# One gated-recurrence, convolution and mixture-of-experts layer step over 288 tokens

A Trainium2 kernel in Tile, and a series of changes to it. Each change is traced through the code, then its result is given.

The kernel normalises 288 tokens, projects them to a convolution branch and eight recurrent heads, projects both back into `acc`, and routes every token to two of 32 experts. Experts run in pairs of 64 rows each: `gather` collects tokens from `h2` by one-hot matmuls, gate and up matmuls fill two `att` banks, and the down projection is scattered back into `acc` by further matmuls. Expert weights arrive on the sync queue into a 14-entry `ring` of 2048-column slots. The last pair's first seven gate tiles are loaded ahead of conditional overflow blocks, which load through a separate `xring` of four `xb` and three `raw` entries. Semaphores and slot releases are generated from the traced accesses, and `issue_after` adds scheduling edges on one engine only.

## The inputs

The reference program's inputs, by name, type and shape:

~~~text
x_prompt: float32 [1, 256, 2048]
x_sample: float32 [8, 4, 2048]
state_conv: float32 [1, 8, 30, 1024]
state_hgrn: float32 [1, 8, 8, 128, 128]
norm_mix: float32 [1, 2048]
w_in: float32 [1, 2048, 6144]
w_dw: float32 [1, 31, 1024]
b_dw: float32 [1, 1024]
ln_conv_g: float32 [1, 1024]
ln_conv_b: float32 [1, 1024]
lb_logits: float32 [2, 1024]
hgrn_norm_g: float32 [1, 128]
w_out: float32 [1, 2048, 2048]
norm_ffn: float32 [1, 2048]
w_router_group: float32 [1, 2048, 4]
b_router_group: float32 [1, 4]
w_router_expert: float32 [1, 2048, 32]
b_router_expert: float32 [1, 32]
w_exp_gate: float32 [1, 32, 2048, 512]
w_exp_up: float32 [1, 32, 2048, 512]
w_exp_down: float32 [1, 32, 512, 2048]
norm_final: float32 [2048]
~~~

## The kernel

This version passes the check below.

~~~python
from contextlib import ExitStack, nullcontext
import numpy as np
import concourse.bass as bass
import concourse.tile as tile
from concourse import mybir
from concourse._compat import with_exitstack
F32 = mybir.dt.float32
F32R = mybir.dt.float32r
BF16 = mybir.dt.bfloat16
I32 = mybir.dt.int32
AF = mybir.ActivationFunctionType
ALU = mybir.AluOpType
AX = mybir.AxisListType
PSUM = bass.MemoryType.PSUM
D = 2048
KT = 16
NP = 256
NS = 32
N = NP + NS
TT = 96
NT = 3
CW = 31
NE = 32
FE = 512
CAP = 64
EXB = 2048
XPAIRS = 4
PS1 = dict(att=2, tp=3, gsm=1)
PS2 = dict(y=2, tp=2, o=1, gsm=1)
PS3 = dict(att=2, tp=2, o=2)
NSPLIT = 2
XA, XB = 3, 4
PRE = 3
LASTPRE = 7
LOPRI = 3000
FIRST = (24, 16)
KORD = list(range(8, 16)) + list(range(8))
EPS = 1e-6
LNEXP = "natural_log_exp_and_others"
def constants():
    p = np.arange(128)
    bq = np.zeros((8, 8, 4))
    for b in range(8):
        bq[b, b] = 1.0
    f = {
        "diag32": np.tile(np.eye(32), (4, 1)),
        "bq": np.broadcast_to(bq.reshape(1, 256), (128, 256)),
        "bv": ((p[:, None] // 4) % 8 == np.arange(8)[None, :]).astype(float),
        "hm": (p[:, None] // 32 == np.arange(4)[None, :]).astype(float),
    }
    g = {
        "ones": np.ones((128, NE)),
        "iota": np.broadcast_to(np.arange(128.0), (128, 128)),
        "pcol": p[:, None].astype(float),
        "tri": (p[:, None] < np.arange(TT)[None, :]).astype(float),
        "sel": (p[:, None] % 64 == np.arange(36)[None, :]).astype(float),
        "e64": np.where(p[:, None] == 0, np.arange(NE) * float(CAP), 0.0),
        "full": np.broadcast_to((np.arange(NE) + 1) * float(CAP), (128, NE)),
        "xbase": np.broadcast_to(EXB - CAP - np.arange(NE) * float(CAP), (128, NE)),
        "thr": np.broadcast_to(np.arange(1.0, 5.0) * CAP, (128, 4)),
        "tri8": np.broadcast_to((np.arange(8)[None, :] < np.arange(8)[:, None]).reshape(1, 64), (128, 64)),
    }
    off = {}
    for i, d in enumerate((f, g)):
        o = 0
        for k, v in d.items():
            off[k] = (i, o, o + v.shape[1])
            o += v.shape[1]
    s, t = p[:, None], p[None, :]
    m = [(s // (2 * h) == t // (2 * h)) & ((s // h) % 2 == 0) & ((t // h) % 2 == 1) for h in (1, 2, 4, 8, 16)]
    m += [np.tile(m[0][:32, :32], (4, 1)), np.tile(m[1][:32, :32], (4, 1))]
    c = {
        "id": np.eye(128, dtype=np.float32),
        "cf": np.concatenate([np.asarray(v, np.float32) for v in f.values()], axis=1),
        "cr": np.concatenate([np.asarray(v, np.float32) for v in g.values()], axis=1),
        "ci": np.concatenate(m, axis=1).astype(np.int32),
    }
    return c, off
CONSTS, COFF = constants()
@with_exitstack
def trunk_step(ctx: ExitStack, tc: tile.TileContext, a, o):
    nc = tc.nc
    V, S, G, T = nc.vector, nc.scalar, nc.gpsimd, nc.tensor
    const = ctx.enter_context(tc.tile_pool(name="const", bufs=1))
    S.preload_act_table_set(LNEXP)
    ident = const.tile([128, 128], F32, name="ident")
    S.dma_start(out=ident, in_=a["id"])
    def C(name):
        i, lo, hi = COFF[name]
        return (cr if i else cf)[:, lo:hi]
    def M(i):
        return ci[:, i * 128:(i + 1) * 128]
    eps = const.tile([128, 1], F32, name="eps")
    V.memset(eps, EPS)
    NPAR = 16 + 8 + 8 + 8 + 16 + 16 + 1
    par = const.tile([128, NPAR], F32, name="par")
    wr = const.tile([128, KT * 36 + 28], F32, name="wr")
    rbias = const.tile([TT, 36], F32, name="rbias")
    lbc = const.tile([128, 8], F32, name="lbc")
    oml = const.tile([128, 8], F32, name="oml")
    nom = const.tile([128, 8], F32, name="nom")
    psz = ctx.enter_context(tc.tile_pool(name="psz", bufs=1, space=PSUM))
    ps_stack = [ExitStack()]
    ps_now = {}
    def banks(**tags):
        ps_stack[0].close()
        ps_stack[0] = ExitStack()
        ps_now.clear()
        ps_now.update(tags, pool=ps_stack[0].enter_context(tc.tile_pool(name="psb", bufs=1, space=PSUM)))
    def bank(tag):
        if tag == "z":
            return psz.tile([128, 512], F32, name=tag, tag=tag, bufs=2)
        return ps_now["pool"].tile([128, 512], F32, name=tag, tag=tag, bufs=ps_now[tag])
    banks(**PS1)
    NSLOT = {"raw": 3, "hi": 2, "lo": 2}
    slots = ctx.enter_context(tc.tile_pool(name="slots", bufs=1))
    def wslot(tag, dt=F32):
        return slots.tile([128, 2048], dt, name=tag, tag=tag, bufs=NSLOT[tag])
    def lnexp():
        return tc.issue_after(S.preload_act_table_set(LNEXP).ins)
    def rsqrt(dst, src, scale, t, n):
        m, y = t[:, 0], t[:, 1]
        V.tensor_scalar(m, src, scale, EPS, op0=ALU.mult, op1=ALU.add)
        S.activation(y, src, AF.Ln, scale=scale, bias=eps[:n])
        S.activation(y, y, AF.Exp, scale=-0.5)
        y2 = t[:, 2]
        V.tensor_mul(y2, y, y)
        V.scalar_tensor_tensor(m, y2, -0.5, m, op0=ALU.mult, op1=ALU.mult)
        V.scalar_tensor_tensor(dst, m, 1.5, y, op0=ALU.add, op1=ALU.mult)
    early, loads = [], []
    def load_cols(src, c):
        w = wslot("raw").rearrange("p (k c) -> p k c", c=128)
        loads.append(nc.sync.dma_start(out=w, in_=src[:, :, c * 128:(c + 1) * 128]).ins)
        return w
    def project(src, c, xh, xl, xf=None, tag="z"):
        w = early.pop(0) if early else load_cols(src, c)
        if xf is not None:
            ps = bank("z")
            for k in range(KT):
                T.matmul(ps[:, :N], w[:, k], xf[k], start=k == 0, stop=k == KT - 1)
            return ps[:, :N]
        wh = wslot("hi", F32R).rearrange("p (k c) -> p k c", c=128)
        wl = wslot("lo", F32R).rearrange("p (k c) -> p k c", c=128)
        with tc.high_priority(LOPRI):
            for h in range(NSPLIT):
                ks = slice(h * KT // NSPLIT, (h + 1) * KT // NSPLIT)
                S.copy(wh[:, ks], w[:, ks])
                V.tensor_sub(wl[:, ks], w[:, ks], wh[:, ks].bitcast(F32))
        ps = bank(tag)
        for i, k in enumerate(KORD):
            T.matmul(ps[:, :N], wh[:, k], xh[k], start=i == 0, stop=False)
            T.matmul(ps[:, :N], wh[:, k], xl[k], start=False, stop=False)
            T.matmul(ps[:, :N], wl[:, k], xh[k], start=False, stop=i == KT - 1)
        return ps[:, :N]
    cl = ctx.enter_context(tc.tile_pool(name="cl", bufs=1))
    def half(pool, name, tag, dt=F32):
        return pool.tile([128, 8, N], dt, name=name, tag=tag)
    def cols(*hs):
        return [h[:, k] for h in hs for k in range(8)]
    xT = cols(half(cl, "xa", "t0"), half(cl, "xb", "t1"))
    hhi = cols(half(cl, "hha", "t2", F32R), half(cl, "hhb", "t3", F32R))
    s1 = ExitStack()
    c1 = s1.enter_context(tc.tile_pool(name="c1", bufs=1))
    cf = c1.tile(list(CONSTS["cf"].shape), F32, name="cf")
    ci = c1.tile(list(CONSTS["ci"].shape), I32, name="ci")
    wdw = c1.tile([128, 8, CW], F32, name="wdw")
    on1024 = c1.tile([128, 128], F32, name="on1024")
    V.memset(on1024, 1.0 / 1024)
    on128 = c1.tile([128, 128], F32, name="on128")
    V.memset(on128, 1.0 / 128)
    hp = s1.enter_context(tc.tile_pool(name="hp", bufs=1))
    hlo = cols(half(hp, "hla", "l0", F32R), half(hp, "hlb", "l1", F32R))
    hT = cols(half(hp, "ha", "c0"), half(hp, "hb", "c1"))
    xs = ExitStack()
    xp = xs.enter_context(tc.tile_pool(name="xp", bufs=1))
    xt = xp.tile([TT, NT, D], F32, name="xt")
    x0, x1 = a["x_prompt"][0], a["x_sample"].rearrange("b t d -> (b t) d")
    def load_x(h):
        cs = slice(h * 1024, (h + 1) * 1024)
        for t in range(2):
            nc.sync.dma_start(out=xt[:, t, cs], in_=x0[t * TT:(t + 1) * TT, cs])
        nc.sync.dma_start(out=xt[0:64, 2, cs], in_=x0[192:256, cs])
        nc.sync.dma_start(out=xt[64:96, 2, cs], in_=x1[:, cs])
    load_x(0)
    prow = xp.tile([NPAR, 128], F32, name="prow")
    r = 0
    for nm, n in (("norm_mix", 16), ("b_dw", 8), ("ln_conv_g", 8), ("ln_conv_b", 8),
                  ("lb_logits", 16), ("norm_ffn", 16), ("hgrn_norm_g", 1)):
        nc.sync.dma_start(out=prow[r:r + n], in_=a[nm].rearrange("l (j p) -> (l j) p", p=128))
        r += n
    load_x(1)
    wdr = xp.tile([CW, 1024], F32, name="wdr")
    w_in = a["w_in"][0].rearrange("(k p) c -> p k c", p=128)
    early += [load_cols(w_in, c) for c in FIRST]
    nc.sync.dma_start(out=wdr, in_=a["w_dw"][0])
    nc.sync.dma_start(out=cf, in_=a["cf"])
    nc.sync.dma_start(out=ci, in_=a["ci"])
    pb = bank("gsm")
    T.transpose(pb[:, :NPAR], prow, ident[:NPAR, :NPAR])
    S.copy(par, pb[:, :NPAR])
    nmix, bdw, lng, lnb, lbl, nffn, hng = (par[:, 0:16], par[:, 16:24], par[:, 24:32], par[:, 32:40],
                                           par[:, 40:56], par[:, 56:72], par[:, 72:73])
    ssq = xp.tile([TT, NT, 2], F32, name="ssq")
    rstd = xp.tile([TT, NT], F32, name="rstd")
    rt = xp.tile([TT, 3, NT], F32, name="rt")
    junk = xp.tile([TT, 1024], F32, name="junk")
    junk2 = xp.tile([TT, 1024], F32, name="junk2")
    def xpose(k, copy):
        pb = bank("tp")
        for t in range(NT):
            T.transpose(pb[:, t * TT:(t + 1) * TT], xt[:, t, k * 128:(k + 1) * 128], ident[:TT, :TT])
        copy(xT[k], pb[:, :N])
    for h in range(2):
        for t in range(NT):
            xv = xt[:, t, h * 1024:(h + 1) * 1024]
            if t < 2:
                S.activation(junk, xv, AF.Square, accum_out=ssq[:, t, h:h + 1])
            else:
                V.scalar_tensor_tensor(junk2, xv, 1.0, xv, op0=ALU.mult, op1=ALU.mult, accum_out=ssq[:, t, h:h + 1])
        if h == 0:
            for k in range(8):
                xpose(k, S.copy if k % 4 == 3 else V.tensor_copy)
    V.reduce_sum(rstd, ssq, axis=AX.X)
    rsqrt(rstd, rstd, 1.0 / D, rt, TT)
    pb = bank("tp")
    for t in range(NT):
        T.transpose(pb[:, t * TT:(t + 1) * TT], rstd[:, t:t + 1].to_broadcast([TT, 128]), ident[:TT, :TT])
    rb = xp.tile([128, N], F32, name="rb")
    V.tensor_copy(rb, pb[:, :N])
    for k in range(8, KT):
        xpose(k, S.copy)
    for k in range(KT):
        V.scalar_tensor_tensor(hT[k], xT[k], nmix[:, k:k + 1], rb, op0=ALU.mult, op1=ALU.mult)
        S.copy(hhi[k], hT[k])
    for k in range(KT):
        V.tensor_sub(hlo[k], hT[k], hhi[k].bitcast(F32))
    pb = bank("gsm")
    for j in range(8):
        T.transpose(pb[:, j * CW:(j + 1) * CW], wdr[:, j * 128:(j + 1) * 128], ident[:CW, :CW])
    S.copy(wdw.rearrange("p j w -> p (j w)"), pb[:, :8 * CW])
    lt = xp.tile([128, 4, 8], F32, name="lt")
    V.tensor_max(lt[:, 0], lbl[:, 0:8], lbl[:, 8:16])
    V.tensor_sub(lt[:, 1], lbl[:, 0:8], lt[:, 0])
    V.tensor_sub(lt[:, 2], lbl[:, 8:16], lt[:, 0])
    S.activation(lt[:, 1:3], lt[:, 1:3], AF.Exp)
    V.tensor_add(lt[:, 3], lt[:, 1], lt[:, 2])
    V.reciprocal(lt[:, 3], lt[:, 3])
    V.tensor_mul(lbc, lt[:, 1], lt[:, 3])
    V.tensor_scalar(oml, lbc, -1.0, 1.0, op0=ALU.mult, op1=ALU.add)
    V.tensor_scalar(nom, oml, -1.0, None, op0=ALU.mult)
    xs.close()
    wk_stack = ExitStack()
    wk = wk_stack.enter_context(tc.tile_pool(name="wk", bufs=1))
    def W(shape, name, bufs=2, dt=F32):
        return wk.tile(shape, dt, name=name, tag=name, bufs=bufs)
    xlg = const.tile([128, N], F32, name="xlg")
    def logits(ps, x, c):
        u = 64 * (c % 2)
        T.matmul(ps[u:u + 64, :N], wr[:, c * 36:c * 36 + 64], x, start=c < 2, stop=c >= KT - 2)
    def x_logits(_):
        ps = bank("tp")
        for c in range(KT):
            logits(ps, xT[c], c)
        S.copy(xlg, ps[:, :N])
    stv = a["state_conv"][0].rearrange("(g b) w c -> (b w) g c", g=2)
    V.memset(wr[:, KT * 36:], 0.0)
    wr3 = wr[:, :KT * 36].rearrange("p (k e) -> p k e", e=36)
    nc.sync.dma_start(out=wr3[:, :, 0:4], in_=a["w_router_group"][0].rearrange("(k p) e -> p k e", p=128))
    nc.sync.dma_start(out=wr3[:, :, 4:36], in_=a["w_router_expert"][0].rearrange("(k p) e -> p k e", p=128))
    nc.sync.dma_start(out=rbias[:, 0:4], in_=a["b_router_group"].to_broadcast([TT, 4]))
    nc.sync.dma_start(out=rbias[:, 4:36], in_=a["b_router_expert"].to_broadcast([TT, 32]))
    V.tensor_mul(wr3, wr3, nffn[:, :, None].to_broadcast([128, KT, 36]))
    nc.sync.dma_start(out=o["new_conv_sample"][0, :, 0:26].rearrange("b w c -> b (w c)"),
                in_=a["state_conv"][0, :, 4:30].rearrange("b w c -> b (w c)"))
    nz = [0]
    def zcol(c):
        nz[0] += 1
        return project(w_in, c, hhi, hlo, hT if nz[0] <= 2 else None)
    conv_in = {}
    def conv_z(j):
        stc = W([120, 2, 128], "stc")
        G.dma_start(out=stc, in_=stv[:, :, j * 128:(j + 1) * 128])
        ps = zcol(8 + j)
        sg = W([128, N], "sg")
        with tc.high_priority():
            S.activation(sg, ps, AF.Sigmoid)
        ps = zcol(j)
        ep = W([128, 30 + NP], "ep")
        es = W([128, 8, 34], "es")
        V.memset(ep[:, 0:30], 0.0)
        us = W([128, NS], "us")
        with tc.high_priority():
            V.tensor_mul(ep[:, 30:], ps[:, :NP], sg[:, :NP])
            V.tensor_mul(us, ps[:, NP:], sg[:, NP:])
        S.copy(es[:, :, 30:34], us.rearrange("p (b t) -> p b t", t=4))
        tp = bank("tp")
        for g in range(2):
            T.transpose(tp[:, g * 120:(g + 1) * 120], stc[:, g], ident[:120, :120])
        S.copy(es[:, :, 0:30], tp[:, :240].rearrange("p (b w) -> p b w", w=30))
        tp = bank("tp")
        T.transpose(tp[:30, 0:128], ep[:, NP:NP + 30], ident)
        T.matmul(tp[32:64, 0:128], us, ident, start=True, stop=True)
        uc = W([64, 128], "uc", 1)
        S.copy(uc[:30], tp[:30, 0:128])
        S.copy(uc[32:64], tp[32:64, 0:128])
        G.dma_start(out=o["new_conv_prompt"][0, 0, :, j * 128:(j + 1) * 128], in_=uc[0:30])
        G.dma_start(out=o["new_conv_sample"][0, :, 26:30, j * 128:(j + 1) * 128], in_=uc[32:64])
        conv_in[j] = (ep, es)
    def conv_taps(j):
        ep, es = conv_in.pop(j)
        if j == 0:
            catc.append(half(hp, "catc", "c0"))
        cr = catc[0][:, j]
        S.activation(cr[:, :NP], ep[:, 0:NP], AF.Identity, scale=wdw[:, j, 0:1], bias=bdw[:, j:j + 1])
        for w in range(1, CW):
            V.scalar_tensor_tensor(cr[:, :NP], ep[:, w:w + NP], wdw[:, j, w:w + 1], cr[:, :NP],
                                   op0=ALU.mult, op1=ALU.add)
        pr = W([128, 992], "pr", 1).rearrange("p (t b w) -> p t b w", t=4, b=8)
        for t in range(4):
            V.tensor_mul(pr[:, t], es[:, :, t:t + CW], wdw[:, j, None, :].to_broadcast([128, 8, CW]))
        V.reduce_sum(cr[:, NP:].rearrange("p (b t) -> p t b", t=4), pr, axis=AX.X)
        V.tensor_scalar(cr[:, NP:], cr[:, NP:], bdw[:, j:j + 1], None, op0=ALU.add)
    catc, cath, parts_hl = [], [], []
    def split(src, j, hi, lo):
        S.copy(hi[:, j], src[:, j])
        V.tensor_sub(lo[:, j], src[:, j], hi[:, j].bitcast(F32))
    def norm_conv():
        craw = catc[0]
        pm = bank("tp")
        for j in range(8):
            T.matmul(pm[:, :N], on1024, craw[:, j], start=j == 0, stop=j == 7)
        pv = bank("tp")
        for j in range(8):
            V.tensor_sub(craw[:, j], craw[:, j], pm[:, :N])
            sq = W([128, N], "sqc")
            sqi = S.activation(sq, craw[:, j], AF.Square)
            T.matmul(pv[:, :N], on1024, sq, start=j == 0, stop=j == 7)
        rs = W([128, N], "rs", 1)
        with tc.issue_after(sqi.ins), lnexp():
            S.activation(rs, pv[:, :N], AF.Ln, bias=eps)
            S.activation(rs, rs, AF.Exp, scale=-0.5)
        for j in range(8):
            V.tensor_mul(craw[:, j], craw[:, j], rs)
            S.activation(craw[:, j], craw[:, j], AF.Silu, scale=lng[:, j:j + 1], bias=lnb[:, j:j + 1])
    grp = {}
    def gate(j):
        ps = zcol(40 + j)
        sg = W([128, N], "sg")
        gt = W([128, N], "gate", 1)
        with tc.high_priority():
            S.activation(sg, ps, AF.Sigmoid)
            V.scalar_tensor_tensor(gt, ps, hng, sg, op0=ALU.mult, op1=ALU.mult)
        V.tensor_mul(cath[0][:, j], cath[0][:, j], gt)
        if not parts_hl:
            parts_hl.extend((half(cl, "chh", "t0", F32R), half(cl, "clh", "t1", F32R)))
        split(cath[0], j, *parts_hl)
    def rms_head(ps, dst, n):
        sq = W([128, n], f"sq{n}")
        sqi = S.activation(sq, ps, AF.Square)
        pm = bank("tp")
        T.matmul(pm[:, :n], on128, sq, start=True, stop=True)
        rs = W([128, n], f"rsh{n}", 1)
        with tc.issue_after(sqi.ins), lnexp():
            S.activation(rs, pm[:, :n], AF.Ln, bias=eps)
            S.activation(rs, rs, AF.Exp, scale=-0.5)
        if n == NP:
            V.tensor_mul(dst, ps, rs)
        else:
            V.tensor_mul(dst, ps.rearrange("p (h t) -> p h t", t=32), rs.rearrange("p (h t) -> p h t", t=32))
    def head(j):
        hh = j % 4
        if hh == 0:
            grp["q"] = W([128, 4, 32], "gsq", 1)
            grp["d"] = W([128, 4, 8], "gsd", 1)
            grp["ps"] = bank("gsm")
        gps = grp["ps"]
        gr = slice(hh * 32, (hh + 1) * 32)
        ps = zcol(24 + j)
        sg = W([128, N], "sg")
        with tc.high_priority():
            S.activation(sg, ps, AF.Sigmoid)
        fg = W([128, N], "fg")
        S.activation(fg, sg, AF.Identity, scale=oml[:, j:j + 1], bias=lbc[:, j:j + 1])
        k = W([128, N], "k")
        S.activation(k, sg, AF.Identity, scale=nom[:, j:j + 1], bias=oml[:, j:j + 1])
        td = {1: fg}
        for h, n in ((2, 144), (4, 72), (8, 32), (16, 16), (32, 8), (64, 4), (128, 2)):
            td[h] = W([128, n], f"td{h}", 1)
            s2 = td[h // 2][:, 0:2 * n].rearrange("p (n u) -> p n u", u=2)
            V.tensor_mul(td[h], s2[:, :, 0], s2[:, :, 1])
        ps = zcol(16 + j)
        sg = W([128, N], "sg")
        q = W([128, N], "q")
        with tc.high_priority():
            S.activation(sg, ps, AF.Sigmoid)
            V.tensor_mul(q, ps, sg)
        qf = W([128, N], "qf")
        V.tensor_mul(qf, q, fg)
        ps = zcol(32 + j)
        v = W([128, N], "v")
        with tc.high_priority():
            S.copy(v, ps)
        parts[j] = (k, q, qf, v, fg, td, gps)
    parts = {}
    def chain(j):
        with tc.high_priority():
            attend(j)
    def attend(j):
        k, q, qf, v, fg, td, gps = parts.pop(j)
        hh = j % 4
        gr = slice(hh * 32, (hh + 1) * 32)
        att = W([128, 3, 128], "att")
        def pair(rhs, pa, i):
            for c in range(2):
                T.matmul(pa[:, i * 2 + c], k[:, c * 128:(c + 1) * 128], rhs[:, c * 128:(c + 1) * 128],
                         start=True, stop=True)
        def grow(h):
            n = (N if h < 4 else NP) // (2 * h)
            kv = k[:, :n * 2 * h].rearrange("p (n u h) -> p n u h", u=2, h=h)
            qv = qf[:, :n * 2 * h].rearrange("p (n u h) -> p n u h", u=2, h=h)
            tv = td[h][:, :2 * n].rearrange("p (n u) -> p n u", u=2)
            V.tensor_mul(kv[:, :, 0], kv[:, :, 0], tv[:, :, 1:2].to_broadcast([128, n, h]))
            V.tensor_mul(qv[:, :, 1], qv[:, :, 1], tv[:, :, 0:1].to_broadcast([128, n, h]))
        def blend(m, src):
            V.copy_predicated(att[:, 0:2], M(m)[:, None, :].to_broadcast([128, 2, 128]), src)
        pa = bank("att").rearrange("p (a b) -> p a b", b=128)
        pair(q, pa, 0)
        pair(qf, pa, 1)
        T.matmul(gps[gr, 0:32], k[:, NP:], q[:, NP:], start=True, stop=True)
        T.matmul(gps[gr, 32:64], k[:, NP:], qf[:, NP:], start=True, stop=True)
        V.tensor_mul(att[:, 0:2], pa[:, 0:2], ident[:, None, :].to_broadcast([128, 2, 128]))
        blend(0, pa[:, 2:4])
        grow(1)
        pa = bank("att").rearrange("p (a b) -> p a b", b=128)
        pair(qf, pa, 0)
        T.matmul(gps[gr, 64:96], k[:, NP:], qf[:, NP:], start=True, stop=True)
        blend(1, pa[:, 0:2])
        grow(2)
        pair(qf, pa, 1)
        T.matmul(gps[gr, 96:224], k[:, NP:], ident, start=True, stop=True)
        T.matmul(gps[gr, 224:352], v[:, NP:], ident, start=True, stop=True)
        S.copy(grp["q"][:, hh], qf[:, NP:])
        S.copy(grp["d"][:, hh], td[4][:, 64:72])
        blend(2, pa[:, 2:4])
        grow(4)
        pa = bank("att").rearrange("p (a b) -> p a b", b=128)
        pair(qf, pa, 0)
        blend(3, pa[:, 0:2])
        grow(8)
        pair(qf, pa, 1)
        blend(4, pa[:, 2:4])
        grow(16)
        pa = bank("att").rearrange("p (a b) -> p a b", b=128)
        for c in range(2):
            for s in (0, 64):
                T.matmul(pa[s:s + 32, c, s + 32:s + 64], k[:, c * 128 + s:c * 128 + s + 32],
                         qf[:, c * 128 + s + 32:c * 128 + s + 64], start=True, stop=True)
        grow(32)
        for c in range(2):
            T.matmul(pa[0:64, c, 64:128], k[:, c * 128:c * 128 + 64], qf[:, c * 128 + 64:c * 128 + 128],
                     start=True, stop=True)
        grow(64)
        T.matmul(pa[:, 2], k[:, 0:128], qf[:, 128:256], start=True, stop=True)
        S.copy(att[0:32, 0:2, 32:64], pa[0:32, 0:2, 32:64])
        S.copy(att[64:96, 0:2, 96:128], pa[64:96, 0:2, 96:128])
        S.copy(att[0:64, 0:2, 64:128], pa[0:64, 0:2, 64:128])
        S.copy(att[:, 2], pa[:, 2])
        kd0 = W([128, 128], "kd0", 1)
        V.tensor_scalar(kd0, k[:, 0:128], td[128][:, 1:2], None, op0=ALU.mult)
        tp = bank("tp").rearrange("p (a b) -> p a b", b=128)
        T.transpose(tp[:, 0], v[:, 0:128], ident)
        T.transpose(tp[:, 1], v[:, 128:256], ident)
        T.transpose(tp[:, 2], kd0, ident)
        T.transpose(tp[:, 3], k[:, 128:256], ident)
        tok = W([128, 4, 128], "tok", 1)
        S.copy(tok, tp)
        po = bank("att")
        T.matmul(po[:, 0:128], tok[:, 0], att[:, 0], start=True, stop=True)
        T.matmul(po[:, 128:256], tok[:, 1], att[:, 1], start=True, stop=False)
        T.matmul(po[:, 128:256], tok[:, 0], att[:, 2], start=False, stop=True)
        T.matmul(po[:, 256:384], tok[:, 2], tok[:, 0], start=True, stop=False)
        T.matmul(po[:, 256:384], tok[:, 3], tok[:, 1], start=False, stop=True)
        st = W([128, 128], "st", 1)
        S.copy(st, po[:, 256:384])
        G.dma_start(out=o["new_hgrn_prompt"][0, 0, j], in_=st)
        if j == 0:
            cath.append(half(hp, "cath", "c1"))
        rms_head(po[:, 0:256], cath[0][:, j, :NP], NP)
    def sample(gi):
        gps, qes, dec = grp["ps"], grp["q"], grp["d"]
        tok = W([128, 2, 128], "toks", 1)
        S.copy(tok.rearrange("p a b -> p (a b)"), gps[:, 96:352])
        att = W([128, 32], "atts", 1)
        V.tensor_mul(att, gps[:, 0:32], C("diag32"))
        V.copy_predicated(att, ci[:, 640:672], gps[:, 32:64])
        V.copy_predicated(att, ci[:, 672:704], gps[:, 64:96])
        att4 = W([128, 4, 32], "att4", 1)
        V.tensor_mul(att4, att[:, None, :].to_broadcast([128, 4, 32]),
                     C("hm")[:, :, None].to_broadcast([128, 4, 32]))
        s0 = []
        for hp_ in range(2):
            hs = (2 * hp_, 2 * hp_ + 1)
            qm = {}
            for hh in hs:
                t = W([128, 8, 128], "s0", 4)
                nc.sync.dma_start(out=t, in_=a["state_hgrn"][0, :, gi * 4 + hh].rearrange("b d v -> d b v"))
                s0.append(t)
                qm[hh] = W([128, 8, 32], "qm", 2)
                V.tensor_mul(qm[hh], C("bq").rearrange("p (b t) -> p b t", t=32),
                             qes[:, None, hh].to_broadcast([128, 8, 32]))
            for b in range(8):
                for hh in hs:
                    T.matmul(gps[hh * 32:(hh + 1) * 32, 352:480], qm[hh][:, b], s0[hh][:, b],
                             start=b == 0, stop=b == 7)
        ost = W([128, 128], "ost", 1)
        S.copy(ost, gps[:, 352:480])
        po = bank("att")
        T.matmul(po[:, 0:128], ost, ident, start=True, stop=False)
        T.matmul(po[:, 0:128], tok[:, 1], att4.rearrange("p h t -> p (h t)"), start=False, stop=True)
        rms_head(po[:, 0:128], cath[0][:, gi * 4:gi * 4 + 4, NP:], 128)
        states[gi] = (s0, tok, dec)
    states = {}
    def sample_state(gi):
        s0, tok, dec = states.pop(gi)
        vx = W([128, 8, 128], "vx", 1)
        G.tensor_mul(vx, tok[:, None, 1].to_broadcast([128, 8, 128]), C("bv")[:, :, None].to_broadcast([128, 8, 128]))
        km = W([128, 4, 128], "km", 1)
        V.tensor_mul(km, tok[:, None, 0].to_broadcast([128, 4, 128]), C("hm")[:, :, None].to_broadcast([128, 4, 128]))
        for hh in range(4):
            G.tensor_mul(s0[hh], s0[hh], dec[:, hh, :, None].to_broadcast([128, 8, 128]))
            for u in range(2):
                pn = bank("att")
                T.matmul(pn, km[:, hh], vx[:, 4 * u:4 * u + 4], start=True, stop=True)
                V.tensor_add(s0[hh][:, 4 * u:4 * u + 4], s0[hh][:, 4 * u:4 * u + 4],
                             pn.rearrange("p (b v) -> p b v", v=128))
            G.dma_start(out=o["new_hgrn_sample"][0, :, gi * 4 + hh].rearrange("b d v -> d b v"), in_=s0[hh])
    for step in ("h0 H0 c0 h1 H1 x t0 c1 h2 H2 t1 c2 h3 H3 t2 s0 c3 h4 H4 t3 c4 S0 h5 H5 t4 c5 h6 H6 t5 c6 h7 H7 t6 c7 s1 g0 g1 t7 g2 n g3 "
                 "g4 g5 g6 g7 S1").split():
        kind, j = step[0], int(step[1:] or 0)
        {"c": conv_z, "t": conv_taps, "h": head, "s": sample, "g": gate, "n": lambda _: norm_conv(), "S": sample_state,
         "H": chain, "x": x_logits}[kind](j)
    chc, clc = half(cl, "chc", "t2", F32R), half(cl, "clc", "t3", F32R)
    for j in range(8):
        split(catc[0], j, chc, clc)
    wk_stack.close()
    s1.close()
    banks(**PS2)
    sm = ctx.enter_context(tc.tile_pool(name="sm", bufs=1))
    acc = sm.tile([TT, NT, D], F32, name="acc")
    xsl = ctx.enter_context(tc.tile_pool(name="xs", bufs=1))
    p2 = ExitStack()
    w2 = p2.enter_context(tc.tile_pool(name="w2", bufs=1))
    chi, clo = cols(chc, parts_hl[0]), cols(clc, parts_hl[1])
    for t in range(2):
        nc.sync.dma_start(out=acc[:, t], in_=x0[t * TT:(t + 1) * TT])
    nc.sync.dma_start(out=acc[0:64, 2], in_=x0[192:256])
    nc.sync.dma_start(out=acc[64:96, 2], in_=x1)
    cr = sm.tile(list(CONSTS["cr"].shape), F32, name="cr")
    nc.sync.dma_start(out=cr, in_=a["cr"])
    onb = sm.tile([TT, TT], BF16, name="onb")
    V.memset(onb, 1.0)
    trib = sm.tile([TT, TT], BF16, name="trib")
    V.tensor_copy(trib, C("tri")[:TT])
    e64 = sm.tile([TT, NE], BF16, name="e64")
    V.tensor_copy(e64, C("e64")[:TT])
    ssq2 = sm.tile([TT, NT, KT], F32, name="ssq2")
    w_out = a["w_out"][0].rearrange("(k p) c -> p k c", p=128)
    prl = bank("gsm")
    ring = ["xa"] * XA + ["xb"] * XB + ["raw", "raw", "raw", "hi", "lo", "hi", "lo"]
    xring = ["xb"] * XB + ["raw"] * 3
    nslot = [0]
    def xslot(over=False):
        r = xring if over else ring
        tag = r[nslot[0] % len(r)]
        nslot[0] += 1
        return wslot(tag) if tag[0] != "x" else xsl.tile([128, 2048], F32, name=tag, tag=tag,
                                                         bufs=XA if tag == "xa" else XB)
    wgv = a["w_exp_gate"][0].rearrange("e (q k p) f -> e q p k f", p=128, k=4)
    wuv = a["w_exp_up"][0].rearrange("e (q k p) f -> e q p k f", p=128, k=4)
    wdv = a["w_exp_down"][0].rearrange("e (k p) (q c) -> e q p k c", p=128, c=512)
    def wload(which, e, q):
        view = (wgv, wuv, wdv)[which]
        if isinstance(e, int) and (which, e, q) in ahead:
            return ahead.pop((which, e, q))
        w = xslot(not isinstance(e, int)).rearrange("p (k c) -> p k c", c=512)
        src = view[e, q] if isinstance(e, int) else view[bass.ds(e, 1), q].rearrange("e p k c -> (e p) k c")
        nc.sync.dma_start(out=w, in_=src)
        return w
    ahead = {}
    def load_ahead(i, e=0):
        which, q, u = i // 8, i % 8 // 2, i % 2
        ahead[which, e + u, q] = wload(which, e + u, q)
    for c in range(KT):
        with tc.high_priority() if c < 2 else nullcontext():
            ps = project(w_out, c, chi, clo, tag="zzyy"[c % 4])
        xc = w2.tile([128, N], F32, name="xc", tag="xc", bufs=3)
        V.tensor_copy(xc, ps)
        logits(prl, xc, c)
        tp = bank("tp").rearrange("p (a b) -> p a b", b=128)
        for t in range(NT):
            T.transpose(tp[:TT, t], xc[:, t * TT:(t + 1) * TT], ident)
        cs = slice(c * 128, (c + 1) * 128)
        V.tensor_add(acc[:, :, cs], acc[:, :, cs], tp[:TT, 0:3])
        jk = w2.tile([TT, 128], F32, name="jk", tag="jk", bufs=2)
        for t in range(NT):
            sqi = S.activation(jk, acc[:, t, cs], AF.Square, accum_out=ssq2[:, t, c:c + 1])
        if c == KT - 2:
            with tc.issue_after(sqi.ins):
                ahead_ln = lnexp()
        if PRE <= c < PRE + XA + XB:
            with tc.issue_after(loads[-1]):
                load_ahead(c - PRE)
    def sv(shape, name, dt=F32):
        return sm.tile(shape, dt, name=name)
    def tv(shape, name, dt=F32):
        return w2.tile(shape, dt, name=name)
    def b3(x, n):
        return x[:, :, None].to_broadcast([TT, NT, n])
    rs2 = sv([TT, NT], "rs2")
    rt2 = sv([TT, 3, NT], "rt2")
    V.reduce_sum(rs2, ssq2, axis=AX.X)
    with ahead_ln:
        rsqrt(rs2, rs2, 1.0 / D, rt2, TT)
    lg = sv([TT, NT, 36], "lg")
    V.tensor_add(xlg, xlg, prl[:, :N])
    tp = bank("tp")
    for t in range(NT):
        T.matmul(tp[:TT, t * 36:(t + 1) * 36], xlg[:, t * TT:(t + 1) * TT], C("sel"), start=True, stop=True)
    for t in range(NT):
        V.scalar_tensor_tensor(lg[:, t], tp[:TT, t * 36:(t + 1) * 36], rs2[:, t:t + 1], rbias,
                               op0=ALU.mult, op1=ALU.add)
    h2 = [cl.tile([TT, D], F32, name=f"h2{t}", tag=f"t{t}") for t in range(NT)]
    for t in range(NT):
        S.activation(h2[t], acc[:, t], AF.Copy, scale=rs2[:, t:t + 1])
    iot = C("iota")[:TT]
    gl = lg[:, :, 0:4]
    gm = sv([TT, NT], "gm")
    V.reduce_max(gm, gl, axis=AX.X)
    ohg = sv([TT, NT, 4], "ohg")
    V.tensor_tensor(ohg, gl, b3(gm, 4), op=ALU.is_equal)
    V.scalar_tensor_tensor(ohg, ohg, -1000.0, iot[:, None, :4].to_broadcast([TT, NT, 4]), op0=ALU.mult, op1=ALU.add)
    gf = tv([TT, NT], "gf")
    V.tensor_reduce(gf, ohg, axis=AX.X, op=ALU.min)
    V.tensor_tensor(ohg, ohg, b3(gf, 4), op=ALU.is_equal)
    eg = tv([TT, NT, 8, 4], "eg")
    V.tensor_mul(eg, lg[:, :, 4:36].rearrange("p t (g e) -> p t e g", e=8),
                 ohg[:, :, None, :].to_broadcast([TT, NT, 8, 4]))
    el = sv([TT, NT, 8], "el")
    V.reduce_sum(el, eg, axis=AX.X)
    df = tv([TT, NT, 8, 8], "df")
    V.tensor_sub(df, el[:, :, None, :].to_broadcast([TT, NT, 8, 8]), el[:, :, :, None].to_broadcast([TT, NT, 8, 8]))
    df1 = df.rearrange("p t a b -> p t (a b)")
    bf = tv([TT, NT, 8, 8], "bf")
    bf1 = bf.rearrange("p t a b -> p t (a b)")
    V.scalar_tensor_tensor(bf1, df1, 0.0, C("tri8")[:TT, None, :].to_broadcast([TT, NT, 64]),
                           op0=ALU.is_equal, op1=ALU.mult)
    V.scalar_tensor_tensor(bf1, df1, 0.0, bf1, op0=ALU.is_gt, op1=ALU.add)
    od = sv([TT, NT, 8], "od")
    V.reduce_sum(od, bf, axis=AX.X)
    def b4(x):
        return x.to_broadcast([TT, NT, 4, 8])
    pk = sv([TT, 3, NT, 8], "pk")
    V.tensor_scalar(pk[:, 2], od, 1.5, None, op0=ALU.is_lt)
    mb = tv([TT, NT, NE], "mb", BF16)
    V.tensor_mul(mb.rearrange("p t (g e) -> p t g e", e=8), b4(pk[:, 2, :, None, :]), b4(ohg[:, :, :, None]))
    oh = tv([TT, 2, NT, NE], "oh")
    for i in range(2):
        V.tensor_scalar(pk[:, i], od, float(i), None, op0=ALU.is_equal)
        V.tensor_mul(oh[:, i].rearrange("p t (g e) -> p t g e", e=8), b4(pk[:, i, :, None, :]),
                     b4(ohg[:, :, :, None]))
    pn, pr = bank("tp"), bank("o")
    for u in range(NT):
        T.matmul(pn[:TT, :NE], onb, mb[:, u], start=u == 0, stop=u == NT - 1)
    for t in range(NT):
        T.matmul(pr[:TT, t * NE:(t + 1) * NE], onb, e64, start=True, stop=False)
        for u in range(t):
            T.matmul(pr[:TT, t * NE:(t + 1) * NE], onb, mb[:, u], start=False, stop=False)
        T.matmul(pr[:TT, t * NE:(t + 1) * NE], trib, mb[:, t], start=False, stop=True)
    exn = tv([TT, NE, 4], "exn")
    V.tensor_tensor(exn, pn[:TT, :NE, None].to_broadcast([TT, NE, 4]),
                    C("thr")[:TT, None, :].to_broadcast([TT, NE, 4]), op=ALU.is_gt)
    ex = sv([TT, 2, NE], "ex")
    V.reduce_sum(ex[:, 0], exn, axis=AX.X)
    xs1 = sv([TT, NE + 1], "xs1")
    V.memset(xs1[:, 0:1], 0.0)
    V.tensor_tensor_scan(xs1[:, 1:], C("ones")[:TT], ex[:, 0], 0.0, op0=ALU.mult, op1=ALU.add)
    V.scalar_tensor_tensor(ex[:, 1], xs1[:, :NE], float(CAP), C("xbase")[:TT], op0=ALU.mult, op1=ALU.add)
    place = pr[:TT, 0:96].rearrange("p (t e) -> p t e", e=NE)
    kk = tv([TT, 2, NT, NE], "kk")
    key = sv([TT, 2, NT], "key")
    ov = tv([TT, NT, NE], "ov")
    V.tensor_tensor(ov, place, C("full")[:TT, None, :].to_broadcast([TT, NT, NE]), op=ALU.is_ge)
    for i in range(2):
        V.tensor_mul(kk[:, i], oh[:, i], place)
    V.reduce_sum(key, kk, axis=AX.X)
    V.tensor_mul(oh, oh, ov[:, None].to_broadcast([TT, 2, NT, NE]))
    V.tensor_mul(oh.rearrange("p i t e -> p (i t) e"), oh.rearrange("p i t e -> p (i t) e"),
                 ex[:, None, 1].to_broadcast([TT, 2 * NT, NE]))
    kx = tv([TT, 2, NT], "kx")
    V.reduce_sum(kx, oh, axis=AX.X)
    V.tensor_add(key, key, kx)
    rows = sv([128, 4, N], "rows")
    xei = sv([1, 9], "xei", I32)
    def weights():
        ge = sv([TT, NT, 4], "ge")
        V.tensor_sub(ge, gl, b3(gm, 4))
        S.activation(ge, ge, AF.Exp)
        v1, v2 = sv([TT, NT], "v1"), sv([TT, NT], "v2")
        V.reduce_max(v1, el, axis=AX.X)
        V.tensor_mul(od, pk[:, 1], el)
        V.reduce_sum(v2, od, axis=AX.X)
        pt = sv([TT, NT], "pt")
        V.reduce_sum(pt, ge, axis=AX.X)
        V.reciprocal(pt, pt)
        wts = sv([TT, 2, NT], "wts")
        dd = sv([TT, NT], "dd")
        V.tensor_sub(dd, v2, v1)
        S.activation(dd, dd, AF.Exp)
        V.tensor_scalar(wts[:, 0], dd, 1.0, None, op0=ALU.add)
        V.reciprocal(wts[:, 0], wts[:, 0])
        V.tensor_mul(wts[:, 0], wts[:, 0], pt)
        V.tensor_mul(wts[:, 1], wts[:, 0], dd)
        for i, src in enumerate((key[:, 0], key[:, 1], wts[:, 0], wts[:, 1])):
            pb = bank("z")
            for t in range(NT):
                T.transpose(pb[:, t * TT:(t + 1) * TT], src[:, t:t + 1].to_broadcast([TT, 128]), ident[:TT, :TT])
            nc.any.tensor_copy(rows[:, i], pb[:, :N])
    def overflow_ids():
        xid = sv([1, 8, NE], "xid")
        V.tensor_tensor(xid, xs1[0:1, None, 1:].to_broadcast([1, 8, NE]),
                        C("iota")[0:1, 0:8, None].to_broadcast([1, 8, NE]), op=ALU.is_le)
        xe = sv([1, 9], "xe")
        V.reduce_sum(xe[:, 0:8], xid, axis=AX.X)
        V.tensor_scalar(xe[:, 0:8], xe[:, 0:8], float(NE - 1), None, op0=ALU.min)
        V.tensor_copy(xe[:, 8:9], xs1[0:1, NE:NE + 1])
        V.tensor_copy(xei, xe)
    p2.close()
    banks(**PS3)
    ek = ctx.enter_context(tc.tile_pool(name="ek", bufs=1))
    def X(shape, name, bufs=2, dt=F32):
        return ek.tile(shape, dt, name=name, tag=name, bufs=bufs)
    behind = [nullcontext()]
    def expert_pair(e0, e1, base, last=False):
        kd = key
        P = X([TT, NT, 128], "P")
        with behind[0]:
            if base:
                kd = X([TT, 2, NT], "kd")
                V.tensor_scalar(kd, key, -float(base), None, op0=ALU.add)
            for t in range(NT):
                V.tensor_scalar(P[:, t], iot, kd[:, 0, t:t + 1], None, op0=ALU.is_equal)
                pi = V.scalar_tensor_tensor(P[:, t], iot, kd[:, 1, t:t + 1], P[:, t], op0=ALU.is_equal, op1=ALU.add)
        xg = cl.tile([128, KT, 128], F32, name="xg", tag="t3")
        def gather(q):
            pb = bank("tp").rearrange("p (a b) -> p a b", b=128)
            for i in range(4):
                k = 4 * q + i
                for t in range(NT):
                    T.matmul(pb[:, i], h2[t][:, k * 128:(k + 1) * 128], P[:, t], start=t == 0, stop=t == NT - 1)
            return V.tensor_mul(xg[:, 4 * q:4 * q + 4], pb, nffn[:, 4 * q:4 * q + 4, None].to_broadcast([128, 4, 128]))
        gather(0)
        pgu = []
        for vi in range(2):
            pg = bank("att")
            for q in range(4):
                w0, w1 = wload(vi, e0, q), wload(vi, e1, q)
                for i in range(4):
                    k = 4 * q + i
                    for u, w in enumerate((w0, w1)):
                        mi = T.matmul(pg[64 * u:64 * u + 64], xg[:, k, 64 * u:64 * u + 64], w[:, i],
                                      start=k == 0, stop=k == KT - 1)
                if vi == 0 and q < 3:
                    with tc.issue_after(mi.ins) if base == 0 and q == 0 else nullcontext():
                        gi = gather(q + 1)
                if vi == 0 and q == 0 and base == 0:
                    with tc.issue_after(pi.ins), tc.issue_after(mi.ins):
                        weights()
                        overflow_ids()
            pgu.append(pg)
        if isinstance(e0, int):
            behind[0] = tc.issue_after(gi.ins)
        if last:
            final_weights()
        sc = X([128, 1], "sc")
        V.tensor_scalar(sc, C("pcol"), float(base), None, op0=ALU.add)
        pj = X([128, N], "pj", 1)
        wc = X([128, 3], "wc")
        for i in range(2):
            V.scalar_tensor_tensor(pj, rows[:, i], sc, rows[:, 2 + i], op0=ALU.is_equal, op1=ALU.mult,
                                   accum_out=wc[:, i:i + 1])
        V.tensor_add(wc[:, 2:3], wc[:, 0:1], wc[:, 1:2])
        V.tensor_scalar(pj, rows[:, 0], sc, None, op0=ALU.is_equal)
        PT = X([128, N], "PT", 1, F32R)
        V.scalar_tensor_tensor(PT, rows[:, 1], sc, pj, op0=ALU.is_equal, op1=ALU.add)
        hid = X([128, FE], "hid", 1)
        si = S.activation(hid, pgu[0], AF.Silu)
        if last:
            with tc.issue_after(si.ins):
                fin["pre"] = lnexp()
        V.tensor_mul(hid, hid, pgu[1])
        pb = bank("tp").rearrange("p (a b) -> p a b", b=128)
        for f in range(4):
            T.transpose(pb[:, f], hid[:, f * 128:(f + 1) * 128], ident)
        hd = X([128, 4, 128], "hd", 1)
        S.copy(hd, pb)
        def scatter(c, py):
            yh, yl = X([128, 512], "yh", 2, F32R), X([128, 512], "yl", 2, F32R)
            S.activation(yh, py, AF.Copy, scale=wc[:, 2:3])
            V.scalar_tensor_tensor(yl, py, wc[:, 2:3], yh.bitcast(F32), op0=ALU.mult, op1=ALU.subtract)
            for t in range(NT):
                pz = bank("att" if last and (3 * c + t) % 2 else "z")
                for i, y in enumerate((yh, yl)):
                    mi = T.matmul(pz[:TT], PT[:, t * TT:(t + 1) * TT], y, start=i == 0, stop=i == 1)
                av = acc[:, t, c * 512:(c + 1) * 512]
                V.tensor_add(av, av, pz[:TT])
            if last:
                final_chunk(c)
            return mi
        before = None
        for c in range(4):
            w0, w1 = wload(2, e0, c), wload(2, e1, c)
            py = bank("o")
            for f in range(4):
                if f == 2 and before:
                    mi = scatter(*before)
                with tc.issue_after(mi.ins) if f == 2 and before else nullcontext():
                    for u, w in enumerate((w0, w1)):
                        T.matmul(py[64 * u:64 * u + 64], hd[:, f, 64 * u:64 * u + 64], w[:, f],
                                 start=f == 0, stop=f == 3)
            before = (c, py)
        scatter(*before)
    fin = {}
    def final_weights():
        row = cl.tile([1, D], F32, name="nfr", tag="t0")
        nc.sync.dma_start(out=row, in_=a["norm_final"][None, :])
        one = X([1, TT], "one", 1)
        V.memset(one, 1.0)
        fin["nf"] = cl.tile([TT, D], F32, name="nf", tag="t1")
        for c in range(4):
            pz = bank("z")
            T.matmul(pz[:TT], one, row[:, c * 512:(c + 1) * 512], start=True, stop=True)
            S.copy(fin["nf"][:, c * 512:(c + 1) * 512], pz[:TT])
        fin["jk"] = cl.tile([TT, 4, 512], F32, name="jk", tag="t2")
        fin["fs"] = X([TT, NT, 4], "fs", 1)
    def final_chunk(c):
        cs = slice(c * 512, (c + 1) * 512)
        nf, jk, fs = fin["nf"], fin["jk"], fin["fs"]
        for t in range(NT):
            av = acc[:, t, cs]
            if c == 3 and t == 2:
                V.scalar_tensor_tensor(jk[:, 3], av, 1.0, av, op0=ALU.mult, op1=ALU.mult, accum_out=fs[:, t, c:c + 1])
            else:
                S.activation(jk[:, t], av, AF.Square, accum_out=fs[:, t, c:c + 1])
            if c < 2:
                V.tensor_mul(av, av, nf[:, cs])
        if c < 3:
            return
        rf = X([TT, NT], "rf", 1)
        V.reduce_sum(rf, fs, axis=AX.X)
        with fin["pre"]:
            rsqrt(rf, rf, 1.0 / D, X([TT, 3, NT], "rft", 1), TT)
        yo, ys = o["y_prompt"][0], o["y_sample"].rearrange("b t d -> (b t) d")
        for t in range(NT):
            r = rf[:, t:t + 1]
            V.scalar_tensor_tensor(acc[:, t, 1024:], acc[:, t, 1024:], r, nf[:, 1024:], op0=ALU.mult, op1=ALU.mult)
            S.activation(acc[:, t, :1024], acc[:, t, :1024], AF.Copy, scale=r)
            if t < 2:
                nc.sync.dma_start(out=yo[t * TT:(t + 1) * TT], in_=acc[:, t])
            else:
                nc.sync.dma_start(out=yo[192:256], in_=acc[0:64, t])
                nc.sync.dma_start(out=ys, in_=acc[64:96, t])
    for p in range(NE // 2 - 1):
        expert_pair(2 * p, 2 * p + 1, 128 * p)
    for i in range(LASTPRE):
        load_ahead(i, NE - 2)
    regular = nslot[0]
    nx = nc.values_load(xei[0:1, 8:9], min_val=0, max_val=8,
                        skip_runtime_bounds_check_because="a sum of at most eight overflow tiles")
    def overflow(i):
        with tc.If(nx > 2 * i):
            ids = [nc.values_load(xei[0:1, 2 * i + u:2 * i + u + 1], engines=[mybir.EngineType.SP],
                                  min_val=0, max_val=NE - 1,
                                  skip_runtime_bounds_check_because="clamped to the last expert on the chip")
                   for u in range(2)]
            nslot[0] = 0
            behind[0] = nullcontext()
            expert_pair(ids[0], ids[1], EXB + 128 * i)
            if i + 1 < XPAIRS:
                overflow(i + 1)
    overflow(0)
    nslot[0] = regular
    expert_pair(NE - 2, NE - 1, 128 * (NE // 2 - 1), last=True)
    ps_stack[0].close()
_INS = ['x_prompt', 'x_sample', 'state_conv', 'state_hgrn', 'norm_mix', 'w_in', 'w_dw', 'b_dw', 'ln_conv_g',
        'ln_conv_b', 'lb_logits', 'hgrn_norm_g', 'w_out', 'norm_ffn', 'w_router_group', 'b_router_group',
        'w_router_expert', 'b_router_expert', 'w_exp_gate', 'w_exp_up', 'w_exp_down', 'norm_final']
_OUTS = [('y_prompt', (1, 256, 2048)), ('y_sample', (8, 4, 2048)), ('new_conv_prompt', (1, 1, 30, 1024)),
         ('new_hgrn_prompt', (1, 1, 8, 128, 128)), ('new_conv_sample', (1, 8, 30, 1024)),
         ('new_hgrn_sample', (1, 8, 8, 128, 128))]
def build(inputs):
    import concourse.bacc as _bacc
    nc = _bacc.Bacc("TRN2", target_bir_lowering=False, num_devices=1)
    arrays, a, o = {}, {}, {}
    for name in _INS + ["id", "cf", "cr", "ci"]:
        arr = np.ascontiguousarray(CONSTS[name] if name in CONSTS else inputs[name])
        arrays[f"in_{name}_dram"] = arr
        a[name] = nc.dram_tensor(f"in_{name}_dram", arr.shape, mybir.dt.from_np(arr.dtype),
                                 kind="ExternalInput").ap()
    for i, (name, shape) in enumerate(_OUTS):
        o[name] = nc.dram_tensor(f"out_{i}_dram", shape, F32, kind="ExternalOutput").ap()
    with tile.TileContext(nc, schedule_with_timeline_sim=True) as tc:
        trunk_step(tc, a, o)
    return nc, arrays
def kernel(**inputs):
    from concourse.bass_utils import run_bass_kernel_spmd as _run
    nc, arrays = build(inputs)
    r = _run(nc, [arrays], core_ids=[0])
    return tuple(r.results[0][f"out_{i}_dram"] for i in range(len(_OUTS)))
~~~

## The check

Each version is built for the chip and then run in the instruction-level simulator with its race detector on. The run must end, and the outputs must be finite and agree with the reference within bounds. A version can fail by a data race (a PSUM bank conflict among them), a semaphore race, a deadlock, NaN or inf, wrong values, a read of memory that it has not written, or a refusal by the build. The simulator fills memory that was never written with NaN and refuses most reads of bytes that still belong to an earlier tile. Tile gives a tile its slot at its first write; tiles of one tag take their slots in the order in which the code first writes them, while other ready work may be reordered; a deadlock over slots is found when the kernel is built.

## Change 1, to the kernel above

~~~diff
--- before.py
+++ after.py
@@ -803,7 +803,12 @@
             T.transpose(pb[:, f], hid[:, f * 128:(f + 1) * 128], ident)
         hd = X([128, 4, 128], "hd", 1)
         S.copy(hd, pb)
-        def scatter(c, py):
+        for c in range(4):
+            w0, w1 = wload(2, e0, c), wload(2, e1, c)
+            py = bank("o")
+            for f in range(4):
+                for u, w in enumerate((w0, w1)):
+                    T.matmul(py[64 * u:64 * u + 64], hd[:, f, 64 * u:64 * u + 64], w[:, f], start=f == 0, stop=f == 3)
             yh, yl = X([128, 512], "yh", 2, F32R), X([128, 512], "yl", 2, F32R)
             S.activation(yh, py, AF.Copy, scale=wc[:, 2:3])
             V.scalar_tensor_tensor(yl, py, wc[:, 2:3], yh.bitcast(F32), op0=ALU.mult, op1=ALU.subtract)
@@ -815,24 +820,10 @@
                 V.tensor_add(av, av, pz[:TT])
             if last:
                 final_chunk(c)
-            return mi
-        before = None
-        for c in range(4):
-            w0, w1 = wload(2, e0, c), wload(2, e1, c)
-            py = bank("o")
-            for f in range(4):
-                if f == 2 and before:
-                    mi = scatter(*before)
-                with tc.issue_after(mi.ins) if f == 2 and before else nullcontext():
-                    for u, w in enumerate((w0, w1)):
-                        T.matmul(py[64 * u:64 * u + 64], hd[:, f, 64 * u:64 * u + 64], w[:, f],
-                                 start=f == 0, stop=f == 3)
-            before = (c, py)
-        scatter(*before)
     fin = {}
     def final_weights():
         row = cl.tile([1, D], F32, name="nfr", tag="t0")
-        nc.sync.dma_start(out=row, in_=a["norm_final"][None, :])
+        G.dma_start(out=row, in_=a["norm_final"][None, :])
         one = X([1, TT], "one", 1)
         V.memset(one, 1.0)
         fin["nf"] = cl.tile([TT, D], F32, name="nf", tag="t1")
~~~

The change inlines `scatter` into the down-projection loop, so each `c` is scattered right after its own `py` matmuls without the `issue_after` edge, and issues the `norm_final` load from `G`. Two things are to be checked: whether every `py`, `yh`, `yl` and `pz` slot is freed by already traced readers before its reuse, and whether the `row` load waits for the last gather's reads of `h2[0]`.

Each trip writes `py = bank("o")` with eight matmuls. `S.activation(yh, py, ...)` and `V.scalar_tensor_tensor(yl, py, ...)` read it before the next `bank("o")`; tag `o` has two slots. `yh` and `yl` have two slots each, read by the same trip's six `pz` matmuls, and `V.tensor_add(av, av, pz[:TT])` reads each `pz`. The last pair puts six `pz` on `att`, whose two banks `pgu[0]` and `pgu[1]` were read while `hid` was made. Every reuse therefore waits on instructions traced earlier.

The loop still makes eight `wload(2, ...)` calls, 24 loads per pair. Fifteen pairs end at 360 mod 14 = 10, so the seven preloads take `hi, lo, hi, lo, xa, xa, xa` and leave `xb` and `raw` to the overflow blocks.

`row` and `h2[0]` share `t0`, one slot. The last pair's readers are `gather(0)` and the three `gather(q + 1)` calls at `vi == 0`, all traced before `final_weights()`. The release depends on all of them, so the `G` load writes after them whatever queue issues it.

Verdict: it passes the check.

Result: the version passed the check.

## Change 2, on top of change 1

~~~diff
--- before.py
+++ after.py
@@ -761,6 +761,8 @@
         gather(0)
         pgu = []
         for vi in range(2):
+            if last and vi == 1:
+                final_weights()
             pg = bank("att")
             for q in range(4):
                 w0, w1 = wload(vi, e0, q), wload(vi, e1, q)
@@ -779,8 +781,6 @@
             pgu.append(pg)
         if isinstance(e0, int):
             behind[0] = tc.issue_after(gi.ins)
-        if last:
-            final_weights()
         sc = X([128, 1], "sc")
         V.tensor_scalar(sc, C("pcol"), float(base), None, op0=ALU.add)
         pj = X([128, N], "pj", 1)
@@ -815,7 +815,7 @@
             for t in range(NT):
                 pz = bank("att" if last and (3 * c + t) % 2 else "z")
                 for i, y in enumerate((yh, yl)):
-                    mi = T.matmul(pz[:TT], PT[:, t * TT:(t + 1) * TT], y, start=i == 0, stop=i == 1)
+                    T.matmul(pz[:TT], PT[:, t * TT:(t + 1) * TT], y, start=i == 0, stop=i == 1)
                 av = acc[:, t, c * 512:(c + 1) * 512]
                 V.tensor_add(av, av, pz[:TT])
             if last:
@@ -823,7 +823,7 @@
     fin = {}
     def final_weights():
         row = cl.tile([1, D], F32, name="nfr", tag="t0")
-        G.dma_start(out=row, in_=a["norm_final"][None, :])
+        nc.sync.dma_start(out=row, in_=a["norm_final"][None, :])
         one = X([1, TT], "one", 1)
         V.memset(one, 1.0)
         fin["nf"] = cl.tile([TT, D], F32, name="nf", tag="t1")
~~~

The change calls `final_weights()` before the last pair's up-projection loads, issues the `norm_final` load from `nc.sync`, and drops an assignment to `mi`. Two things are to be checked: whether every `gather` reading `h2` is traced before `row`, `nf` and `jk` take tags `t0`, `t1` and `t2`, and whether the `row` load's wait on the sync queue depends on no load queued behind it.

`gather(0)` stands above the `vi` loop, and `gather(q + 1)` runs at `vi == 0` for `q` 0, 1 and 2. All four are traced when `last and vi == 1` becomes true, and each `h2[t]` has received its 16 reads of this pair. `row`, `nf` and `jk` take `t0`, `t1` and `t2`, one slot each, held by `h2[0]` to `h2[2]`. A slot is released after every traced accessor, so no read of `h2` is overtaken.

On sync, `row` is traced behind the last gate load, `wload(0, e1, 3)`, and ahead of eight up and eight down loads. It waits for `gather(3)`, whose matmuls read `h2` and `P` and are traced after the gate matmuls of `q` 2. Those read tiles popped from `ahead`: `LASTPRE = 7` covers `q` 0 to 2 of both experts, loaded before the overflow blocks. The `xg` slot was last read by earlier pairs. The chain contains no load behind `row`, so it closes no circle. The dropped `mi` is read only beside the gate matmul that binds it.

Verdict: it passes the check.

Result: the version passed the check.

## Change 3, to the kernel above

~~~diff
--- before.py
+++ after.py
@@ -810,7 +810,7 @@
             for t in range(NT):
                 pz = bank("att" if last and (3 * c + t) % 2 else "z")
                 for i, y in enumerate((yh, yl)):
-                    mi = T.matmul(pz[:TT], PT[:, t * TT:(t + 1) * TT], y, start=i == 0, stop=i == 1)
+                    T.matmul(pz[:TT], PT[:, t * TT:(t + 1) * TT], y, start=i == 0, stop=i == 1)
                 av = acc[:, t, c * 512:(c + 1) * 512]
                 V.tensor_add(av, av, pz[:TT])
             if last:
~~~

The change stops binding the `pz` matmul to `mi` inside `scatter`, leaving `return mi` in place. Two things are to be checked: whether `mi` in `return mi` resolves to an instruction already bound in `expert_pair`, and whether the `py` matmuls at `f == 2` and later stay correct and free of slot deadlock with the `issue_after` edge starting from that instruction.

With no assignment left in `scatter`, `mi` there is a free name of the enclosing `expert_pair`. In that call `mi = T.matmul(pg[64 * u:64 * u + 64], ...)` has run 2 · 4 · 4 · 2 = 64 times before the down projection. `scatter` is first called at `c` 1 and returns the last of them, the up matmul of `k` 15 and `u` 1, and `mi = scatter(*before)` rebinds the same object. The name is always bound, to an instruction of the same call.

The edge now runs from that up matmul to the `py` matmuls at `f == 2`. They read `hd`, made from `hid`, which reads `pgu[1]`, so they already follow it. `pz` shares no data with them. By the PSUM page of the Trainium skill, a group's first matmul clears bits only in its own bank; `py` lies in an `o` bank and `pz` in `z` or `att`, so the open `py` sum survives any interleaving. `py` of trip `c + 1` reuses the bank of `c - 1`, whose two readers were traced during trip `c`. Every slot wait points backwards.

Verdict: it passes the check.

Result: the version passed the check.

## Change 4, on top of change 1

~~~diff
--- before.py
+++ after.py
@@ -803,12 +803,7 @@
             T.transpose(pb[:, f], hid[:, f * 128:(f + 1) * 128], ident)
         hd = X([128, 4, 128], "hd", 1)
         S.copy(hd, pb)
-        for c in range(4):
-            w0, w1 = wload(2, e0, c), wload(2, e1, c)
-            py = bank("o")
-            for f in range(4):
-                for u, w in enumerate((w0, w1)):
-                    T.matmul(py[64 * u:64 * u + 64], hd[:, f, 64 * u:64 * u + 64], w[:, f], start=f == 0, stop=f == 3)
+        def scatter(c, py):
             yh, yl = X([128, 512], "yh", 2, F32R), X([128, 512], "yl", 2, F32R)
             S.activation(yh, py, AF.Copy, scale=wc[:, 2:3])
             V.scalar_tensor_tensor(yl, py, wc[:, 2:3], yh.bitcast(F32), op0=ALU.mult, op1=ALU.subtract)
~~~

The change replaces the down-projection loop header, its weight loads and its `py` matmuls with a `def scatter(c, py)` line over the statements that follow. Two things are to be checked: whether `scatter` runs for all four `c` with a written `py`, so that `acc` receives every expert's output, and whether `final_chunk` runs in the last pair, so that `y_prompt` and `y_sample` are written.

The `def scatter(c, py)` line now ends `expert_pair`, and the loop over `c` is gone. Its body never runs, so `acc` gets no expert output and `final_chunk` writes no `y`. Those faults lie in the values; the build stops earlier, over slots.

The eight `wload(2, ...)` calls went with the loop, so a pair takes 16 ring entries. After fifteen pairs `nslot[0]` is 240, and 240 mod 14 = 2. The seven preloads take entries 2 to 8: one `xa`, all four `xb`, two `raw`. Their readers are the last pair's gate matmuls. `overflow(0)` resets `nslot[0]`, so the block's first `wload` asks for `xring[0]`, an `xb`.

The block is scheduled as one unit and waits for an `xb`. The gate matmuls that would free one need `xg`, tag `t3`, one slot, which the block writes first. The circle is closed. Behind it, the last pair's third `xa` load finds one slot under a preload and two under its own up tiles, and `row` waits on `t0` for gathers from `h2[0]` that cannot finish.

Verdict: it deadlocks.

Result: the version deadlocked.

~~~text
DeadlockException: Deadlock detected!
Tile nfr_9688 (needed by I-9689, InstDMACopy from kernel.py::821) is waiting for a slot of tag 't0' of pool 'cl' (bufs=1); all of that tag's slots are held by h20_5885.
Tile xa_9676 (needed by I-9677, InstDMACopy from kernel.py::587) is waiting for a slot of tag 'xa' (without tag= or offset=, a tile's tag is its name) of pool 'xs' (bufs=3); all of that tag's slots are held by xa_8753, xa_9664, xa_9666.
Tile xb_8806 (needed by I-8774, BassTileConditionalBlock from kernel.py::866) is waiting for a slot of tag 'xb' (without tag= or offset=, a tile's tag is its name) of pool 'xs' (bufs=4); all of that tag's slots are held by xb_8755, xb_8757, xb_8759, xb_8761.
If the tiles on a line above must be live at the same time, raise bufs= for their tag or give some of them another tag.
[cut]
~~~
